# A change to a kernel

A Trainium2 kernel in raw Bass. Each change is traced through the code before it is run; then its result is given, and at the end why.

## The inputs

From the reference program:

~~~python
D_MODEL = 1024
BATCH = 1
SEQ = 512
DEPTH = 2
DEC_BATCH = 1
DEC_SEQ = 32
PAST_LEN = 256
CHUNK = 64
N_A_LAYERS = DEPTH // 2
N_B_LAYERS = DEPTH - N_A_LAYERS
CONV_CH = D_MODEL
CONV_WIDTH = 31
N_HEADS = 16
QK_NOPE = 64
QK_ROPE = 32
V_HEAD = 64
KV_LORA = 256
Q_LORA = 512
ROPE_THETA = 10000.0
QBLOCK = 128
NORM_EPS = 1e-6
ATTN_SCALE = 1.0 / math.sqrt(QK_NOPE + QK_ROPE)
kernel_name = 'yoco_conformer_conv_mla_stream_step'
_drawn_inputs = setup_inputs
def setup_inputs(seed: int = 0) -> dict:
    key = jax.random.key(seed)
    ks = jax.random.split(key, 24)
    f32 = jnp.float32
    nrm = lambda k, shape, fan: jax.random.normal(k, shape, f32) * (fan ** -0.5)
    gain = lambda k, shape: 1.0 + 0.05 * jax.random.normal(k, shape, f32)
    small = lambda k, shape: 0.02 * jax.random.normal(k, shape, f32)
    return {
        'x_prompt': jax.random.normal(ks[0], (BATCH, SEQ, D_MODEL), f32),
        'x_sample': jax.random.normal(ks[1], (DEC_BATCH, DEC_SEQ, D_MODEL), f32),
        'state_conv': jax.random.normal(ks[2], (N_A_LAYERS, DEC_BATCH, CONV_WIDTH - 1, CONV_CH), f32),
        'cache_kv_latent': jax.random.normal(ks[3], (DEC_BATCH, PAST_LEN, KV_LORA), f32),
        'cache_k_rope': jax.random.normal(ks[4], (DEC_BATCH, PAST_LEN, QK_ROPE), f32),
        'g_pre': gain(ks[5], (DEPTH, D_MODEL)),
        'g_post': gain(ks[6], (DEPTH, D_MODEL)),
        'w_a_in': nrm(ks[7], (N_A_LAYERS, D_MODEL, 3 * CONV_CH), D_MODEL),
        'w_a_dw': nrm(ks[8], (N_A_LAYERS, CONV_WIDTH, CONV_CH), CONV_WIDTH),
        'b_a_dw': small(ks[9], (N_A_LAYERS, CONV_CH)),
        'g_a_ln': gain(ks[10], (N_A_LAYERS, CONV_CH)),
        'b_a_ln': small(ks[11], (N_A_LAYERS, CONV_CH)),
        'w_a_out': nrm(ks[12], (N_A_LAYERS, CONV_CH, D_MODEL), CONV_CH),
        'g_kv_in': gain(ks[13], (D_MODEL,)),
        'w_kv_a': nrm(ks[14], (D_MODEL, KV_LORA + QK_ROPE), D_MODEL),
        'g_kv_a': gain(ks[15], (KV_LORA,)),
        'w_kv_b': nrm(ks[16], (KV_LORA, N_HEADS * (QK_NOPE + V_HEAD)), KV_LORA),
        'w_b_in': nrm(ks[17], (N_B_LAYERS, D_MODEL, Q_LORA + N_HEADS * V_HEAD), D_MODEL),
        'g_q_a': gain(ks[18], (N_B_LAYERS, Q_LORA)),
        'w_q_b': nrm(ks[19], (N_B_LAYERS, Q_LORA, N_HEADS * (QK_NOPE + QK_ROPE)), Q_LORA),
        'w_b_out': nrm(ks[20], (N_B_LAYERS, N_HEADS * V_HEAD, D_MODEL), N_HEADS * V_HEAD),
    }
def setup_inputs(seed=0):
    import zlib
    import numpy as np
    out = dict(_drawn_inputs(seed))
    spreads = {}
    factors = {}
    for name, (base, spread) in spreads.items():
        noise = np.random.default_rng([zlib.crc32(name.encode()), seed]).standard_normal(out[name].shape)
        drawn = base * np.exp(spread * noise) if base else spread * noise
        out[name] = __import__('jax').numpy.asarray(drawn.astype(out[name].dtype))
    for name, factor in factors.items():
        out[name] = (out[name] * factor).astype(out[name].dtype)
    return out
~~~

## The kernel

This version passes the check below. Parts that the changes do not touch are left out, as marked.

~~~python
from contextlib import ExitStack
import concourse.bass as bass
from concourse import mybir
F32 = mybir.dt.float32
F32R = mybir.dt.float32r
BF16 = mybir.dt.bfloat16
ALU = mybir.AluOpType
ACT = mybir.ActivationFunctionType
AX_X = mybir.AxisListType.X
P = 128
D = 1024
KD = D // P
SEQ, DEC, PAST = 512, 32, 256
T = SEQ + DEC
HB = T // 2
NB = 2
LORA = 256
KL = LORA // P
QL = 512
KQ = QL // P
HEADS, NOPE, ROPE, VH = 16, 64, 32, 64
# ... lines 22 to 24 left out
SKEYS = KEYS - SEQ
WIDTH = 31
HIST = WIDTH - 1
VCOLS = HIST + SEQ + HIST + DEC
CCOLS = VCOLS - HIST
# ... lines 30 to 32 left out
NEG = -1e30
STAGES = 5
RING = 16
POOL_TAPS = 7
PADDS = POOL_TAPS - 1
LAST_DVE_TAPS, PE_TAPS = 13, 10
# ... lines 39 to 44 stand in the diff
U_Q = U_KV + KD
U_Z = U_Q + KD
U_G = U_Z + 2 * KD
GU = KQ + KL
U_BO = U_G + NG * GU
UNITS = U_BO + 2 * KD
# ... lines 51 to 94 left out
V_BDW = V_DW + 8 * WIDTH
# ... lines 96 to 113 left out
def build(nc, x_t, state_t, ckv_t, ckr_t, w_in, w_ao, w_kv, w_bi, w_qb, w_kb, w_bo, vecs_d, cc_d, ss_d, krs_d,
          y_out, conv_out, c_out, kr_out):
    ctx = ExitStack()
    with ctx:
        def sem(name):
            return ctx.enter_context(nc.semaphore(name))
        def keep(name, shape, dt=F32, side="left"):
            return ctx.enter_context(nc.sbuf_tensor(name, shape, dt, side=side))
        def region(side, *specs):
            st = ExitStack()
            return st, [st.enter_context(nc.sbuf_tensor(n, s, d, side=side)) for n, s, d in specs]
        xT = keep("xT", [P, KD, T])
        zs = keep("zs", [P, KD, T])
# ... lines 127 to 133 left out
        ones = keep("ones", [P, P])
        warm = keep("warm", [1, 1])
        mean_b = keep("mean_b", [P, T])
        rstd_b = keep("rstd_b", [P, T])
        var_b = keep("var_b", [P, T])
        early = keep("early", [1, P], BF16)
        neg = keep("neg", [1, CHUNK], BF16)
        negmax = keep("negmax", [P, 2, 2])
        rowmax = keep("rowmax", [P, 2, 2])
        rowsum = keep("rowsum", [P, 2, 2])
        rinv = keep("rinv", [P, 2, 2])
        sq = keep("sq", [P, 4, HB], F32, "right")
# ... lines 146 to 155 stand in the diff
        c_hi = keep("c_hi", [P, KL, KEYS], F32R, "right")
        c_lo = keep("c_lo", [P, KL, KEYS], F32R, "right")
        right, (qa, cf, kr_ps) = region("right", ("qa", [P, KQ, T], F32), ("cf", [P, KL, KEYS], F32),
                                        ("kr_ps", [2 * ROPE, HB], F32))
        right.close()
        left.close()
        left, (kT, probs, qT, vt, ident) = region(
# ... lines 163 to 165 left out
        right, (pT, rope_a, rope_r) = region(
            "right", ("pT", [P, 2, 512], F32), ("rope_a", [P, 2, HB], F32), ("rope_r", [P, 2, T], F32))
        right.close()
        left.close()
        right, (fsq,) = region("right", ("fsq", [P, NB, 6, HB], F32))
        right.close()
        left, (o_hi, o_lo, btop_hi, btop_lo) = region(
            "left", ("o_hi", [P, KD, T], F32R), ("o_lo", [P, KD, T], F32R),
            ("btop_hi", [P, 8, 512], F32R), ("btop_lo", [P, 8, 512], F32R))
        left.close()
# ... lines 176 to 181 stand in the diff
        stage_in = [sem(f"stage_in{i}") for i in range(STAGES)]
        conv_out_done, rope_moved, krows_in, outs_done = (
            sem("conv_out_done"), sem("rope_moved"), sem("krows_in"), sem("outs_done"))
# ... lines 185 to 191 stand in the diff
        p_evac, psq_done, c_hi_done, qn_hi_done = sem("p_evac"), sem("psq_done"), sem("c_hi_done"), sem("qn_hi_done")
        g_evac_act, exp_done, pt_evac_act = sem("g_evac_act"), sem("exp_done"), sem("pt_evac_act")
        oo_hi, f_evac, fsq_done = sem("oo_hi"), sem("f_evac"), sem("fsq_done")
        const_set, dve_self, var_done, rstd_done = sem("const_set"), sem("dve_self"), sem("var_done"), sem("rstd_done")
        scaled = sem("scaled")
        u_full, u_lo = sem("u_full"), sem("u_lo")
        tap_done, y_ready = sem("tap_done"), sem("y_ready")
        ln_norm, yz_full = sem("ln_norm"), sem("yz_full")
        h_done, xn_full, xn_lo_dve = sem("h_done"), sem("xn_full"), sem("xn_lo_dve")
        xsum_done = sem("xsum_done")
        osum_done, hsum_done, qsum_done, fsum_done = sem("osum_done"), sem("hsum_done"), sem("qsum_done"), sem("fsum_done")
        kr_done, c_full, qn_full = sem("kr_done"), sem("c_full"), sem("qn_full")
        g_evac_dve, rope_done, max_done, prob_done, pt_evac_dve, att_done = (
            sem("g_evac_dve"), sem("rope_done"), sem("max_done"), sem("prob_done"), sem("pt_evac_dve"), sem("att_done"))
        oo_lo, y_done = sem("oo_lo"), sem("y_done")
        pool_self, y_done_pool = sem("pool_self"), sem("y_done_pool")
        pool_set, lo_done, v_done, padd_done = sem("pool_set"), sem("lo_done"), sem("v_done"), sem("padd_done")
        yz_lo, xn_lo, c_lo_done, qn_lo_done = sem("yz_lo"), sem("xn_lo"), sem("c_lo_done"), sem("qn_lo_done")
        xstat_done, mt_done, ystat_done, ymean_done, o_done, ostat_done, hstat_done = (
            sem("xstat_done"), sem("mt_done"), sem("ystat_done"), sem("ymean_done"), sem("o_done"), sem("ostat_done"), sem("hstat_done"))
        ptap_done = sem("ptap_done")
        p_done, pstat_done, g_done = sem("p_done"), sem("pstat_done"), sem("g_done")
        scores_done, pt_done, pv_done, f_done, fstat_done = (
            sem("scores_done"), sem("pt_done"), sem("pv_done"), sem("f_done"), sem("fstat_done"))
        def blk(b):
# ... lines 217 to 222 stand in the diff
            n = unit_cols(u)
            if u >= U_G:
                m = u - U_G
                if m < NG * GU + KD:
                    return rlow_hi[:, m % 8, 0:n], rlow_lo[:, m % 8, 0:n]
                return btop_hi[:, m % 8, 0:n], btop_lo[:, m % 8, 0:n]
            s = u % RING
            if s < 8:
                return rlow_hi[:, s, 0:n], rlow_lo[:, s, 0:n]
            return rtop_hi[:, s - 8, 0:n], rtop_lo[:, s - 8, 0:n]
        def wait_slot(act, u):
            if u < RING:
                return
            if u < U_KV:
                act.wait_ge(mt_done, 3 * (u // 8 - 1))
            elif u < U_Q:
                act.wait_ge(o_done, 12)
            elif u < U_Z:
# ... lines 241 to 263 left out
        def scale_unit(dve, u):
# ... lines 265 to 267 left out
            nc.vector.tensor_scalar(raw, raw, vecs[:, gain:gain + 1], None, ALU.mult).then_inc(scaled, 1)
        def hi(act, u):
            act.wait_ge(stage_in[u % STAGES], 16 * (u // STAGES + 1))
            wait_slot(act, u)
            if unit_gain(u) is not None:
                act.wait_ge(scaled, u - U_KV + 1)
            nc.scalar.activation(slot(u)[0], stage[:, u % STAGES, 0:unit_cols(u)], ACT.Copy).then_inc(hi_done, 1)
        def lo(pool, u):
            pool.wait_ge(hi_done, u + 1)
            h, l = slot(u)
            nc.gpsimd.tensor_tensor(l, stage[:, u % STAGES, 0:unit_cols(u)], h.bitcast(F32),
                                    ALU.subtract).then_inc(lo_done, 1)
        def ready(pe, u):
            pe.wait_ge(lo_done, u + 1)
        def mm3(out, w, xh, xl, start, stop):
            wh, wl = w
            nc.tensor.matmul(out, wh, xh, start=start, stop=False)
            nc.tensor.matmul(out, wh, xl, start=False, stop=False)
            return nc.tensor.matmul(out, wl, xh, start=False, stop=stop)
        def cols(w, c, n=P):
            return w[0][:, c:c + n], w[1][:, c:c + n]
        block = ctx.enter_context(nc.Block())
        @block.sync
        def _(sp):
# ... lines 292 to 304 left out
            sp.dma_start(state[:], state_t).then_inc(state_in, 16)
            for j in range(KD):
                for u in range(8 * (j + 1), 8 * (j + 2)):
                    load(u)
                sp.wait_ge(v_done, j + 1)
                sp.dma_start(conv_out[:, j, 0:HIST], v[:, j % 2, SEQ:SEQ + HIST]).then_inc(conv_out_done, 16)
                sp.dma_start(conv_out[:, j, HIST:2 * HIST], v[:, j % 2, VCOLS - HIST:VCOLS]).then_inc(conv_out_done, 16)
# ... lines 312 to 333 left out
            for g in range(NG):
# ... lines 335 to 340 left out
                if g:
                    first = U_G + GU * (g + 1)
# ... lines 343 to 354 left out
            sp.wait_ge(conv_out_done, 32 * KD)
        @block.scalar
        def _(act):
# ... lines 358 to 365 left out
            def sqrt_of(n, b=None):
                s = slice(0, T) if b is None else blk(b)
                act.wait_ge(var_done, n + 1)
                nc.scalar.activation(var_b[:, s], var_b[:, s], ACT.Sqrt).then_inc(sqrt_done, 1)
            for n in range(4):
                xsquare(n)
            hi(act, 0)
            hi(act, 1)
# ... lines 374 to 376 left out
            hi(act, 2)
            hi(act, 3)
            xsquare(6)
            xsquare(7)
            for n in range(2 * KD):
                b, k = divmod(n, KD)
                act.wait_ge(u_full, n + 1)
                nc.scalar.activation(act_hi[:, k, blk(b)], y[:, k, blk(b)], ACT.Copy).then_inc(uhi_done, 1)
                if n < 4:
                    hi(act, 4 + n)
                if n >= KD:
                    hi(act, n)
                if n == 6:
                    sqrt_of(N_IN + 1, 1)
# ... lines 391 to 397 stand in the diff
                act.wait_ge(v_done, j + 1)
                if i >= PRODS:
                    act.wait_ge(padd_done, PADDS * j + max(1, i - PRODS))
                elif j:
# ... lines 402 to 449 stand in the diff
            def evac_o(n):
                b, m = divmod(n, KD)
                act.wait_ge(o_done, n + 1)
                nc.scalar.activation(y[:, m, blk(b)], ps[:, n % 4, 0:HB], ACT.Square).then_inc(osq_done, 1)
                nc.scalar.activation(zs[:, m, blk(b)], ps[:, n % 4, 0:HB], ACT.Copy).then_inc(o_evac, 1)
            def split_yz(n):
                b, k = divmod(n, KD)
                act.wait_ge(yz_full, n + 1)
                nc.scalar.activation(act_hi[:, k, blk(b)], y[:, k, blk(b)], ACT.Copy).then_inc(yz_hi, 1)
# ... lines 459 to 465 stand in the diff
                nc.scalar.activation(y[:, k, blk(b)], y[:, k, blk(b)], ACT.Silu, bias=vecs[:, V_BLN + k:V_BLN + k + 1],
                                     scale=vecs[:, V_GLN + k:V_GLN + k + 1]).then_inc(ln_silu, 1)
                if n >= 1:
                    split_yz(n - 1)
                if n in AO_AFTER:
                    hi(act, U_AO + KD + AO_AFTER.index(n))
# ... lines 472 to 478 left out
            def xn_split(n):
                b, m = divmod(n, KD)
                act.wait_ge(xn_full, n + 1)
                nc.scalar.activation(act_hi[:, m, blk(b)], zs[:, m, blk(b)], ACT.Copy).then_inc(xn_hi, 1)
            def evac_p(p):
                kind, m, b = TASKS3[p]
                src = ps[:, p % 4, 0:HB]
                act.wait_ge(p_done, p + 1)
                if kind == "z":
                    nc.scalar.activation(zs[:, m, blk(b)], src, ACT.Silu).then_inc(p_evac, 1)
                elif kind == "q":
                    nc.scalar.activation(y[:, KL + m, blk(b)], src, ACT.Square).then_inc(psq_done, 1)
                    nc.scalar.activation(qa[:, m, blk(b)], src, ACT.Copy).then_inc(p_evac, 1)
                elif m < KL:
                    nc.scalar.activation(y[:, m, blk(b)], src, ACT.Square).then_inc(psq_done, 1)
                    nc.scalar.activation(cf[:, m, blk(b)], src, ACT.Copy).then_inc(p_evac, 1)
                else:
                    if b:
                        act.wait_ge(kr_done, 1)
                    nc.scalar.activation(kr_ps[:], ps[0:2 * ROPE, p % 4, 0:HB], ACT.Copy).then_inc(p_evac, 1)
# ... lines 499 to 542 left out
            for k in range(KL):
                nc.scalar.activation(c_hi[:, k, T:KEYS], cf[:, k, T:KEYS], ACT.Copy).then_inc(c_hi_done, 1)
# ... lines 545 to 552 left out
            for p in range(ZTASK, len(TASKS3)):
# ... lines 554 to 560 left out
                if C_AT <= i < C_AT + KL:
                    k = i - C_AT
                    act.wait_ge(c_full, k + 1)
                    nc.scalar.activation(c_hi[:, k, 0:T], cf[:, k, 0:T], ACT.Copy).then_inc(c_hi_done, 1)
                if Q_AT <= i < Q_AT + KQ:
                    k = i - Q_AT
                    act.wait_ge(qn_full, k + 1)
                    nc.scalar.activation(qn_hi[:, k, :], qa[:, k, :], ACT.Copy).then_inc(qn_hi_done, 1)
            def gevac(n):
# ... lines 570 to 573 left out
                bank = task_bank(n)
# ... lines 575 to 602 left out
            def pt_evac(i):
# ... lines 604 to 606 left out
                nc.scalar.activation(pT[:, 0, 0:n], ps[:, 4, 0:n], ACT.Copy).then_inc(pt_evac_act, 1)
# ... lines 608 to 617 left out
            def oo_split(n):
                b, k = divmod(n, KD)
                nc.scalar.activation(o_hi[:, k, blk(b)], zs[:, k, blk(b)], ACT.Copy).then_inc(oo_hi, 1)
            def evac_f(n):
# ... lines 622 to 625 left out
                nc.scalar.activation(fsq[:, b, m if m < 6 else m - 4, :], ps[:, n % 4, 0:HB], ACT.Square).then_inc(fsq_done, 1)
                nc.scalar.activation(zs[:, m, blk(b)], ps[:, n % 4, 0:HB], ACT.Copy,
# ... lines 628 to 631 left out
            for i in range(KD):
                hi(act, U_BO + KD + i)
# ... lines 634 to 637 left out
            sqrt_of(N_F + 1, 1)
        @block.vector
        def _(dve):
            self_count = [0]
            def link(ins):
# ... lines 643 to 648 stand in the diff
            nc.vector.memset(ones[:], 1.0).then_inc(const_set, 1)
            def fold(sums, more, got, count, done, after=0):
                dve.wait_ge(got, count)
                if after:
                    dve.wait_ge(done, after)
                nc.vector.tensor_tensor(sums, sums, more, ALU.add).then_inc(done, 1)
            def variance(n, src, count, b=None):
                s = slice(0, T) if b is None else blk(b)
                dst = var_b[:, s] if b is not None else two(var_b[:])
                nc.vector.tensor_scalar(dst, src, 1.0 / count, EPS, ALU.mult, ALU.add).then_inc(var_done, 1)
            def inverse(n, dst, b=None):
                s = slice(0, T) if b is None else blk(b)
                dve.wait_ge(sqrt_done, n + 1)
                nc.vector.reciprocal(dst[:, s], var_b[:, s]).then_inc(rstd_done, 1)
                dve.wait_ge(rstd_done, n + 1)
            def xfold(b, i):
                if i < 4:
                    fold(y[:, 0:2, blk(b)], y[:, 2 * i:2 * i + 2, blk(b)], xsq_done, 4 * b + i + 1, xsum_done,
# ... lines 667 to 674 left out
            def u_split(n):
                b, k = divmod(n, KD)
                dve.wait_ge(uhi_done, n + 1)
                nc.vector.tensor_tensor(act_lo[:, k, blk(b)], y[:, k, blk(b)], act_hi[:, k, blk(b)].bitcast(F32),
                                        ALU.subtract).then_inc(u_lo, 1)
            dve.wait_ge(vecs_in, 16)
            for n in range(2 * KD):
# ... lines 682 to 688 left out
                if n == 6:
                    dve.wait_ge(xstat_done, 2)
                    variance(N_IN + 1, ps[:, 5, 0:HB], D, 1)
                if n == KD:
                    inverse(N_IN + 1, rstd_b, 1)
                nc.vector.scalar_tensor_tensor(out=y[:, k, blk(b)], in0=xT[:, k, blk(b)],
                                               scalar=vecs[:, V_PRE0 + k:V_PRE0 + k + 1],
                                               in1=rstd_b[:, blk(b)], op0=ALU.mult, op1=ALU.mult).then_inc(u_full, 1)
# ... lines 697 to 709 stand in the diff
                        ins = nc.vector.tensor_scalar(dst, src, tap, vecs[:, V_BDW + j:V_BDW + j + 1], ALU.mult, ALU.add)
                    elif w == 1:
                        ins = nc.vector.tensor_scalar(dst, src, tap, None, ALU.mult)
                    else:
                        dve.wait_ge(tap_done, taps_issued - 1)
                        ins = nc.vector.scalar_tensor_tensor(out=dst, in0=src, scalar=tap, in1=dst,
                                                             op0=ALU.mult, op1=ALU.add)
# ... lines 717 to 731 stand in the diff
                    dve.wait_ge(tap_done, taps_issued)
                    dve.wait_ge(ptap_done, 1)
                    nc.vector.tensor_tensor(y[:, j, 0:SEQ], outs[0], ps[:, 0, 0:SEQ], ALU.add)
                    ins = nc.vector.tensor_tensor(y[:, j, SEQ:T], outs[1], ps[:, 1, 0:DEC], ALU.add)
                ins.then_inc(y_ready, 1)
# ... lines 737 to 748 stand in the diff
            def centre(n):
                b, k = divmod(n, KD)
                return link(nc.vector.tensor_tensor(y[:, k, blk(b)], y[:, k, blk(b)], mean_b[:, blk(b)], ALU.subtract))
            def gate(n):
                b, k = divmod(n, KD)
                dve.wait_ge(ln_silu, n + 1)
                dve.wait_ge(gate_done, k + 1)
                nc.vector.tensor_tensor(y[:, k, blk(b)], y[:, k, blk(b)], zs[:, k, blk(b)], ALU.mult).then_inc(yz_full, 1)
# ... lines 757 to 760 left out
            for n in range(2 * KD):
# ... lines 762 to 766 left out
                nc.vector.tensor_tensor(y[:, k, blk(b)], y[:, k, blk(b)], rstd_b[:, blk(b)], ALU.mult).then_inc(ln_norm, 1)
# ... lines 768 to 771 left out
            def residual(b, gain, evacuated, count, done, between=None):
# ... lines 773 to 778 left out
                for m in range(KD):
                    following = scale(m + 1) if m + 1 < KD else 0
                    dve.wait_ge(dve_self, scaled_at)
                    nc.vector.tensor_tensor(xT[:, m, blk(b)], xT[:, m, blk(b)], zs[:, m, blk(b)], ALU.add).then_inc(done, 1)
# ... lines 783 to 785 left out
            def rotate_keys(b):
# ... lines 787 to 789 left out
                dst = kr[2 * ROPE:3 * ROPE, blk(b)]
# ... lines 791 to 794 left out
                nc.vector.tensor_tensor(dst, dst, tmp, ALU.add).then_inc(kr_done, 1)
# ... lines 796 to 810 left out
            for b in range(NB):
# ... lines 812 to 832 left out
                for m in range(KD):
                    nc.vector.tensor_tensor(zs[:, m, blk(b)], xT[:, m, blk(b)], mean_b[:, blk(b)], ALU.mult).then_inc(xn_full, 1)
# ... lines 835 to 868 left out
            for k in range(KL):
                nc.vector.scalar_tensor_tensor(out=cf[:, k, 0:T], in0=cf[:, k, 0:T], scalar=vecs[:, V_KVA + k:V_KVA + k + 1],
                                               in1=rstd_b[:], op0=ALU.mult, op1=ALU.mult).then_inc(c_full, 1)
# ... lines 872 to 875 left out
            for k in range(KQ):
                nc.vector.scalar_tensor_tensor(out=qa[:, k, :], in0=qa[:, k, :], scalar=vecs[:, V_QA + k:V_QA + k + 1],
                                               in1=rstd_b[:], op0=ALU.mult, op1=ALU.mult).then_inc(qn_full, 1)
            def gevac(n):
# ... lines 880 to 883 left out
                bank = task_bank(n)
                dve.wait_ge(g_done, n + 1)
                if kind == "rope":
                    src = ps[:, bank, 0:HB]
# ... lines 888 to 895 left out
                    nc.vector.tensor_tensor(rope_r[:, g % 2, blk(half)], rope_a[:, 0, :], rope_a[:, 1, :],
                                            ALU.add).then_inc(rope_done, 1)
# ... lines 898 to 909 left out
            def maxima(i):
# ... lines 911 to 918 left out
                nc.vector.tensor_scalar(negmax[:, i % 2, 0:heads], rowmax[:, i % 2, 0:heads], -SCALE, None,
                                        ALU.mult).then_inc(max_done, 1)
# ... lines 921 to 941 left out
            def gated(i):
                g, s = divmod(i, NS)
                dve.wait_ge(pv_done, i + 1)
                if s < 8:
                    m, q = 2 * g + s // 4, P * (s % 4)
                    nc.vector.tensor_tensor(zs[:, m, q:q + P], ps[:, out_bank(i), 0:P], zs[:, m, q:q + P], ALU.mult).then_inc(att_done, 1)
                else:
                    dst = zs[:, 2 * g:2 * g + 2, SEQ:T]
                    nc.vector.tensor_tensor(dst, ps[:, out_bank(i), 0:2 * DEC].rearrange("p (m q) -> p m q", m=2), dst,
                                            ALU.mult).then_inc(att_done, 1)
# ... lines 952 to 969 left out
            for n in range(2 * KD):
                b, k = divmod(n, KD)
                dve.wait_ge(oo_hi, n + 1)
                nc.vector.tensor_tensor(o_lo[:, k, blk(b)], zs[:, k, blk(b)], o_hi[:, k, blk(b)].bitcast(F32),
                                        ALU.subtract).then_inc(oo_lo, 1)
            for b, more, count in ((0, 2, 4), (1, 2, 8), (0, 4, 10), (0, 2, 12)):
                fold(fsq[:, b, 0:2, :], fsq[:, b, more:more + 2, :], fsq_done, count, fsum_done, {10: 1, 12: 3}.get(count, 0))
            for b in range(NB):
                dve.wait_ge(fstat_done, b + 1)
                variance(N_F + b, ps[:, 4 + b, 0:HB], D, b)
                inverse(N_F + b, rstd_b, b)
                dve.wait_ge(f_evac, (12, 16)[b])
                for m in range(POOL_FINAL + 1):
                    if m < POOL_FINAL:
                        at = link(nc.vector.tensor_tensor(zs[:, m, blk(b)], zs[:, m, blk(b)], rstd_b[:, blk(b)], ALU.mult))
                    if m:
                        dve.wait_ge(dve_self, before)
                        nc.vector.tensor_tensor(xT[:, m - 1, blk(b)], xT[:, m - 1, blk(b)], zs[:, m - 1, blk(b)],
                                                ALU.add).then_inc(y_done, 1)
                    before = at
                if b == 0:
# ... lines 991 to 1034 stand in the diff
            for n in range(2 * KD):
                b, k = divmod(n, KD)
                rest(y[:, k, blk(b)], act_hi[:, k, blk(b)], act_lo[:, k, blk(b)], n + 1, yz_lo, yz_hi)
                if n + 1 in AO_AFTER:
                    lo(pool, U_AO + KD + AO_AFTER.index(n + 1))
            def xn_rest(n):
                b, m = divmod(n, KD)
                rest(zs[:, m, blk(b)], act_hi[:, m, blk(b)], act_lo[:, m, blk(b)], n + 1, xn_lo, xn_hi)
            for u in range(U_KV, U_KV + 7):
                lo(pool, u)
            for n in range(0, KD, 2):
                xn_rest(n)
            for u in range(U_KV + 7, U_Z):
                lo(pool, u)
            for n in range(KD, 2 * KD, 2):
                xn_rest(n)
            for k in range(KL):
                rest(cf[:, k, T:KEYS], c_hi[:, k, T:KEYS], c_lo[:, k, T:KEYS], k + 1, c_lo_done, c_hi_done)
# ... lines 1053 to 1073 left out
            for b in range(NB):
                pool.wait_ge(rstd_done, N_F + b + 1)
                pool.wait_ge(f_evac, (12, 16)[b])
                for m in range(POOL_FINAL, KD):
                    nc.gpsimd.tensor_tensor(zs[:, m, blk(b)], zs[:, m, blk(b)], rstd_b[:, blk(b)],
                                            ALU.mult).then_inc(pool_self, 1)
                    if m > POOL_FINAL:
                        pool.wait_ge(pool_self, (KD - POOL_FINAL) * b + m - POOL_FINAL)
                        nc.gpsimd.tensor_tensor(xT[:, m - 1, blk(b)], xT[:, m - 1, blk(b)], zs[:, m - 1, blk(b)],
                                                ALU.add).then_inc(y_done_pool, 1)
                pool.wait_ge(pool_self, (KD - POOL_FINAL) * (b + 1))
                nc.gpsimd.tensor_tensor(xT[:, KD - 1, blk(b)], xT[:, KD - 1, blk(b)], zs[:, KD - 1, blk(b)],
                                        ALU.add).then_inc(y_done_pool, 1)
        @block.tensor
        def _(pe):
            def sums(bank, src, k, done=None):
                ins = nc.tensor.matmul(ps[:, bank, 0:HB], ones[:], src, start=k == 0, stop=k == KD - 1)
                if done is not None:
                    ins.then_inc(done, 1)
            pe.wait_ge(const_set, 1)
            def xstat(b):
# ... lines 1095 to 1108 stand in the diff
                        for k in range(KD):
                            if b == 0:
                                ready(pe, k)
                                if k == 4:
# ... lines 1113 to 1138 stand in the diff
                first, last = i == 0, i == PE_TAPS - 1
                nc.tensor.matmul(ps[:, 0, 0:SEQ], diags[i], v[:, (KD - 1) % 2, w:w + SEQ], start=first, stop=last)
# ... lines 1141 to 1148 stand in the diff
                        ready(pe, units + k)
                    if fresh is not None:
                        fresh(k)
                    last = mm3(ps[:, bank, 0:HB], cols(slot(units + k), P * m), act_hi[:, k, blk(b)],
                               act_lo[:, k, blk(b)], k == 0, k == KD - 1)
                    if stats is not None and k == KD // 2 - 1:
                        stats()
                return last
            def square_sums(bank, src, tiles=2):
                for i in range(tiles):
                    last = nc.tensor.matmul(ps[:, bank, 0:HB], ones[:], src[:, i, :], start=i == 0, stop=i == tiles - 1)
                return last
            def ostat(b):
                pe.wait_ge(osum_done, 3 * (b + 1))
                square_sums(4 + b, y[:, 0:2, blk(b)]).then_inc(ostat_done, 1)
# ... lines 1164 to 1170 stand in the diff
                    last = product(m, U_AO, m, 0, [k])
                    if k == KD - 1:
                        last.then_inc(o_done, 1)
            for n in range(4, 2 * KD):
                b, m = divmod(n, KD)
# ... lines 1176 to 1178 left out
                product(n % 4, U_AO + 8 * (m // 4), m % 4, b, range(KD),
                        {KD: lambda: ostat(0), KD + 4: lambda: hstat(0)}.get(n)).then_inc(o_done, 1)
            def cstat():
                pe.wait_ge(psq_done, 2 * KL + KQ)
                for b in range(NB):
                    last = square_sums(4 + b, y[:, 0:KL, blk(b)], KL)
                last.then_inc(pstat_done, 1)
            def qstat():
                pe.wait_ge(qsum_done, 2)
                for b in range(NB):
                    last = square_sums(6 + b, y[:, KL:KL + 2, blk(b)])
                last.then_inc(pstat_done, 1)
            for p, (kind, m, b) in enumerate(TASKS3):
# ... lines 1192 to 1195 left out
                units, col = {"kv": (U_KV, m), "q": (U_Q, m), "z": (U_Z + 8 * (m // 4), m % 4)}[kind]
# ... lines 1197 to 1211 left out
            def gtask(n):
                g, i = divmod(n, NTASK)
                kind, m, half, _ = GTASKS[i]
                bank = task_bank(n)
# ... lines 1216 to 1249 left out
            def scores(i):
# ... lines 1251 to 1259 left out
                if s < 8:
                    q, n = P * (s % 4), P * (s % 4 + 1)
                    for e in range(2):
                        h = GH * (g % 2) + 2 * (s // 4) + e
                        bank = 2 * (i % 2) + e
# ... lines 1265 to 1363 left out
def kernel(x_prompt, x_sample, state_conv, cache_kv_latent, cache_k_rope,
# ... lines 1365 to 1410 left out
    outs = {"y_out": (P, KD, T), "conv_out": (P, KD, 2 * HIST), "c_out": (P, KL, T), "kr_out": (ROPE, T)}
# ... lines 1412 to 1422 left out
~~~

## The check

Each version is built for the chip and then run in the instruction-level simulator with its race detector on. The run must end, and the outputs must be finite and agree with the reference within bounds. A version can fail by a data race, a semaphore race, a deadlock, NaN or inf, wrong values, a read of memory that it has not written, or a refusal by the build. The simulator fills memory that was never written with NaN and refuses most reads of bytes that still belong to an earlier tile.

## Change 1, to the kernel above

~~~diff
--- before.py
+++ after.py
@@ -39,6 +39,10 @@
 def tap_split(j):
     return (LAST_DVE_TAPS, LAST_DVE_TAPS + PE_TAPS) if j == KD - 1 else (WIDTH - POOL_TAPS, WIDTH - POOL_TAPS)
 PRODS = 4
+GLU_AHEAD = 6
+YMEAN, YSQ = (2, 3), (7, 4)
+def folds(j):
+    return 2 * j
 U_IN = 0
 U_AO = U_IN + 8 * KD
 U_KV = U_AO + 2 * KD
@@ -146,10 +150,10 @@
         left, (act_hi, act_lo, rtop_hi, rtop_lo) = region(
             "left", ("act_hi", [P, KD, T], F32R), ("act_lo", [P, KD, T], F32R),
             ("rtop_hi", [P, 8, 512], F32R), ("rtop_lo", [P, 8, 512], F32R))
-        right, (y, v, sig, a_sb, prod, part, acc, state) = region(
+        right, (y, v, sig, prod, part, ysums, state) = region(
             "right", ("y", [P, KD, T], F32), ("v", [P, 2, VCOLS], F32), ("sig", [P, T], F32),
-            ("a_sb", [P, T], F32), ("prod", [P, PRODS, CCOLS], F32), ("part", [P, 2, CCOLS], F32),
-            ("acc", [P, 2, CCOLS], F32), ("state", [P, KD, HIST], F32))
+            ("prod", [P, PRODS, CCOLS], F32), ("part", [P, 2, CCOLS], F32),
+            ("ysums", [P, 2, T], F32), ("state", [P, KD, HIST], F32))
         right.close()
         qn_hi = keep("qn_hi", [P, KQ, T], F32R, "right")
         qn_lo = keep("qn_lo", [P, KQ, T], F32R, "right")
@@ -176,6 +180,8 @@
         diags = [cc[:, P * i:P * i + P] for i in range(4)] + [kr[:, P * i:P * i + P] for i in range(6)]
         eye = mean_b[:, 0:P]
         ps = ctx.enter_context(nc.psum_tensor("ps", [P, 8, 512], F32))
+        flat = ps[:].rearrange("p b n -> p (b n)")
+        acc = [flat[:, 4 * 512 + CCOLS * i:4 * 512 + CCOLS * i + CCOLS] for i in range(2)]
         x_in = [sem(f"x_in{i}") for i in range(4)]
         vecs_in, tables_in, state_in = sem("vecs_in"), sem("tables_in"), sem("state_in")
         cache_in, c_stored = sem("cache_in"), sem("c_stored")
@@ -185,7 +191,9 @@
         hi_done = sem("hi_done")
         xsq_done, uhi_done = sem("xsq_done"), sem("uhi_done")
         sqrt_done = sem("sqrt_done")
-        mt_evac, prod_done, ysq_done, gate_done = sem("mt_evac"), sem("prod_done"), sem("ysq_done"), sem("gate_done")
+        sig_done, z_evac, prod_done, ysq_done, gate_done = (
+            sem("sig_done"), sem("z_evac"), sem("prod_done"), sem("ysq_done"), sem("gate_done"))
+        state_put, fold_done = sem("state_put"), sem("fold_done")
         diag_done = sem("diag_done")
         ln_silu, yz_hi = sem("ln_silu"), sem("yz_hi")
         o_evac, osq_done, hsq_done, xn_hi = sem("o_evac"), sem("osq_done"), sem("hsq_done"), sem("xn_hi")
@@ -217,6 +225,10 @@
             return slice(b * HB, (b + 1) * HB)
         def pair(b0):
             return ps[:, b0:b0 + 2, 0:HB]
+        def joined(q):
+            return flat[:, 1024 * q + 512 - HB:1024 * q + 512 + HB]
+        def half_of(q, b):
+            return ps[:, 2 * q + b, 512 - HB:512] if b == 0 else ps[:, 2 * q + b, 0:HB]
         def two(ap):
             return ap.rearrange("p (b t) -> p b t", b=NB)
         def slot(u):
@@ -391,7 +403,7 @@
             def ysquare(j):
                 act.wait_ge(y_ready, j + 1)
                 if j >= 2:
-                    act.wait_ge(ystat_done, j - 1)
+                    act.wait_ge(fold_done, folds(max(1, j - 2)))
                 nc.scalar.activation(sq[:, 2 * (j % 2):2 * (j % 2) + 2, :], two(y[:, j, :]), ACT.Square).then_inc(ysq_done, 1)
             def tap_product(j, i):
                 w, after = tap_split(j)[1] + i, i + PRODS
@@ -402,48 +414,56 @@
                     act.wait_ge(padd_done, PADDS * (j - 1) + (after if after < POOL_TAPS else max(1, i)))
                 nc.scalar.activation(prod[:, i % PRODS, :], v[:, j % 2, w:w + CCOLS], ACT.Copy,
                                      scale=vecs[:, V_DW + WIDTH * j + w:V_DW + WIDTH * j + w + 1]).then_inc(prod_done, 1)
-            for j in range(KD):
-                nxt = 8 * (j + 1)
-                act.wait_ge(mt_done, 3 * j + 1)
-                if j >= 1:
-                    act.wait_ge(v_done, j)
-                nc.scalar.activation(two(sig[:]), pair(2 * ((3 * j) % 2)), ACT.Sigmoid).then_inc(mt_evac, 1)
-                def copy_a():
-                    act.wait_ge(mt_done, 3 * j + 2)
-                    nc.scalar.activation(two(a_sb[:]), pair(2 * ((3 * j + 1) % 2)), ACT.Copy).then_inc(mt_evac, 1)
-                if j == 0:
-                    copy_a()
-                else:
-                    for u in range(4):
-                        hi(act, nxt + u)
+            act.wait_ge(state_in, 16)
+            for j in range(KD + 1):
+                nxt, c = 8 * (j + 1), j - 1
+                taps = WIDTH - tap_split(c)[1] if c >= 0 else 0
+                def products(*which):
+                    for i in which:
+                        if i < taps:
+                            tap_product(c, i)
+                def units(*which):
+                    for i in which:
+                        if j < KD:
+                            hi(act, nxt + i)
+                products(0, 1)
+                if j < KD:
+                    if j >= 2:
+                        act.wait_ge(y_ready, j - 1)
+                    nc.scalar.activation(v[:, j % 2, HIST + SEQ:2 * HIST + SEQ], state[:, j, :], ACT.Copy).then_inc(state_put, 1)
+                units(0, 1)
+                products(2)
+                units(2)
+                products(3)
+                units(3)
+                if j < KD:
+                    act.wait_ge(mt_done, 3 * j + 1)
+                    if j >= 1:
+                        act.wait_ge(v_done, j)
+                    nc.scalar.activation(sig[:], joined((3 * j) % 2), ACT.Sigmoid).then_inc(sig_done, 1)
                 if j >= 2:
                     ysquare(j - 2)
-                if j > 0:
-                    copy_a()
-                if j == 1:
-                    for i in range(4):
-                        hi(act, nxt + 4 + i)
-                for i in range(WIDTH - tap_split(j)[1]):
-                    if i < 4 and 2 <= j < KD - 1:
-                        hi(act, nxt + 4 + i)
-                    tap_product(j, i)
-                    if i == 3:
-                        act.wait_ge(mt_done, 3 * j + 3)
-                        nc.scalar.activation(two(zs[:, j, :]), pair(2 * ((3 * j + 2) % 2)), ACT.Copy).then_inc(mt_evac, 1)
+                units(4)
+                products(4)
+                units(5)
+                products(5)
+                units(6)
+                products(6)
+                units(7)
+                products(7)
                 if j == KD - 3:
                     act.wait_ge(pool_set, 2)
                     for i in range(PE_TAPS):
                         col = V_DW + WIDTH * (KD - 1) + LAST_DVE_TAPS + i
                         nc.scalar.activation(diags[i], eye, ACT.Copy, scale=vecs[:, col:col + 1]).then_inc(diag_done, 1)
-            ysquare(KD - 2)
-            act.wait_ge(mt_evac, 3 * KD)
-            hi(act, U_AO + 4)
+                if j < KD:
+                    act.wait_ge(mt_done, 3 * j + 3)
+                    nc.scalar.activation(zs[:, j, :], joined((3 * j + 2) % 2), ACT.Copy).then_inc(z_evac, 1)
+            act.wait_ge(z_evac, KD)
             for j in range(KD):
                 nc.scalar.activation(zs[:, j, :], zs[:, j, :], ACT.Silu).then_inc(gate_done, 1)
-            for u in range(U_AO + 5, U_AO + 7):
-                hi(act, u)
             load_table(ACT.Sqrt)
-            act.wait_ge(ystat_done, KD - 2)
+            act.wait_ge(fold_done, folds(KD - 3))
             act.wait_ge(y_ready, KD)
             for b in range(NB):
                 nc.scalar.activation(sq[:, 2 + b, :], y[:, KD - 1, blk(b)], ACT.Square).then_inc(ysq_done, 1)
@@ -459,7 +479,6 @@
             for b in range(NB):
                 sqrt_of(N_LN + b, b)
             load_table(ACT.Silu)
-            hi(act, U_AO + 7)
             for n in range(2 * KD):
                 b, k = divmod(n, KD)
                 act.wait_ge(ln_norm, n + 1)
@@ -643,6 +662,7 @@
                 self_count[0] += 1
                 ins.then_inc(dve_self, 1)
                 return self_count[0]
+            nc.vector.memset(v[:, :, 0:HIST], 0.0)
             nc.vector.memset(neg[:], NEG)
             nc.vector.memset(early[:, CHUNK:P], 0.0)
             nc.vector.memset(early[:, 0:CHUNK], 1.0)
@@ -697,13 +717,32 @@
                 if n:
                     u_split(n - 1)
             u_split(2 * KD - 1)
+            def glu(j):
+                a = joined((3 * j + 1) % 2)
+                dve.wait_ge(sig_done, j + 1)
+                dve.wait_ge(mt_done, 3 * j + 2)
+                if j >= 2:
+                    dve.wait_ge(conv_out_done, 32 * (j - 1))
+                    dve.wait_ge(y_ready, j - 1)
+                nc.vector.tensor_tensor(v[:, j % 2, HIST:HIST + SEQ], a[:, 0:SEQ], sig[:, 0:SEQ], ALU.mult)
+                nc.vector.tensor_tensor(v[:, j % 2, 2 * HIST + SEQ:VCOLS], a[:, SEQ:T], sig[:, SEQ:T],
+                                        ALU.mult).then_inc(v_done, 1)
+            def finish(out, a, b):
+                nc.vector.tensor_tensor(out[0], a[:, 0:SEQ], b[:, 0:SEQ], ALU.add)
+                return nc.vector.tensor_tensor(out[1], a[:, SEQ + HIST:CCOLS], b[:, SEQ + HIST:CCOLS], ALU.add)
             taps_issued = 0
+            glu(0)
             for j in range(KD):
+                last = j == KD - 1
+                taps = tap_split(j)[0]
                 dve.wait_ge(v_done, j + 1)
+                dve.wait_ge(state_put, j + 1)
                 if j:
                     dve.wait_ge(y_ready, j)
-                for w in range(tap_split(j)[0]):
-                    dst = acc[:, w % 2, :]
+                for w in range(taps):
+                    if w == taps - GLU_AHEAD and not last:
+                        glu(j + 1)
+                    dst = acc[w % 2]
                     src = v[:, j % 2, w:w + CCOLS]
                     tap = vecs[:, V_DW + WIDTH * j + w:V_DW + WIDTH * j + w + 1]
                     if w == 0:
@@ -717,15 +756,13 @@
                     ins.then_inc(tap_done, 1)
                     taps_issued += 1
                 dve.wait_ge(tap_done, taps_issued)
-                nc.vector.tensor_tensor(acc[:, 0, :], acc[:, 0, :], acc[:, 1, :], ALU.add).then_inc(tap_done, 1)
+                dve.wait_ge(padd_done, PADDS * j + WIDTH - tap_split(j)[1] - 1)
+                rest = part[:, j % 2, :]
+                finish((rest[:, 0:SEQ], rest[:, SEQ + HIST:CCOLS]), acc[1], rest).then_inc(tap_done, 1)
                 taps_issued += 1
                 dve.wait_ge(tap_done, taps_issued)
-                dve.wait_ge(padd_done, PADDS * j + WIDTH - tap_split(j)[1] - 1)
-                last = j == KD - 1
-                outs = (acc[:, 0, 0:SEQ], acc[:, 0, SEQ + HIST:CCOLS]) if last else (y[:, j, 0:SEQ], y[:, j, SEQ:T])
-                nc.vector.tensor_tensor(outs[0], acc[:, 0, 0:SEQ], part[:, j % 2, 0:SEQ], ALU.add)
-                ins = nc.vector.tensor_tensor(outs[1], acc[:, 0, SEQ + HIST:CCOLS], part[:, j % 2, SEQ + HIST:CCOLS],
-                                              ALU.add)
+                outs = (rest[:, 0:SEQ], rest[:, SEQ + HIST:CCOLS]) if last else (y[:, j, 0:SEQ], y[:, j, SEQ:T])
+                ins = finish(outs, acc[0], rest)
                 if last:
                     ins.then_inc(tap_done, 1)
                     taps_issued += 1
@@ -737,12 +774,12 @@
             def moments(b):
                 s = blk(b)
                 dve.wait_ge(ymean_done, b + 1)
-                n = link(nc.vector.tensor_scalar(mean_b[:, s], ps[:, 4 + b, 0:HB], 1.0 / D, None, ALU.mult))
+                n = link(nc.vector.tensor_scalar(mean_b[:, s], ps[:, YMEAN[b], 0:HB], 1.0 / D, None, ALU.mult))
                 dve.wait_ge(dve_self, n)
                 n = link(nc.vector.tensor_tensor(rstd_b[:, s], mean_b[:, s], mean_b[:, s], ALU.mult))
                 dve.wait_ge(dve_self, n)
-                dve.wait_ge(ystat_done, KD + b)
-                n = link(nc.vector.scalar_tensor_tensor(out=var_b[:, s], in0=ps[:, 6 + b, 0:HB], scalar=1.0 / D,
+                dve.wait_ge(ystat_done, b + 1)
+                n = link(nc.vector.scalar_tensor_tensor(out=var_b[:, s], in0=ps[:, YSQ[b], 0:HB], scalar=1.0 / D,
                                                         in1=rstd_b[:, s], op0=ALU.mult, op1=ALU.subtract))
                 dve.wait_ge(dve_self, n)
                 nc.vector.tensor_scalar(var_b[:, s], var_b[:, s], 0.0, EPS, ALU.max, ALU.add).then_inc(var_done, 1)
@@ -991,44 +1028,63 @@
                     fold(fsq[:, 1, 0:2, :], fsq[:, 1, 4:6, :], fsq_done, 14, fsum_done, 2)
         @block.gpsimd
         def _(pool):
-            nc.gpsimd.memset(v[:, :, 0:HIST], 0.0)
             nc.gpsimd.memset(eye, 0.0).then_inc(pool_set, 1)
             pool.wait_ge(pool_set, 1)
             nc.gpsimd.affine_select(out=eye, in_=eye, compare_op=ALU.not_equal, fill=1.0, base=0,
                                     pattern=[[-1, P]], channel_multiplier=1).then_inc(pool_set, 1)
             for u in range(2 * KD):
                 lo(pool, u)
-            pool.wait_ge(state_in, 16)
-            for j in range(KD):
-                nxt = 8 * (j + 1)
-                last = j == KD - 1
-                if 0 < j < KD - 1:
-                    for u in range(4):
-                        lo(pool, nxt + u)
-                if j >= 2:
+            def tap_add(j, i):
+                p = part[:, j % 2, :]
+                if i == 1 and j >= 2:
                     pool.wait_ge(y_ready, j - 1)
-                    pool.wait_ge(conv_out_done, 32 * (j - 1))
-                nc.gpsimd.tensor_copy(v[:, j % 2, HIST + SEQ:2 * HIST + SEQ], state[:, j, :])
-                pool.wait_ge(mt_evac, 3 * j + 2)
-                nc.gpsimd.tensor_tensor(v[:, j % 2, HIST:HIST + SEQ], a_sb[:, 0:SEQ], sig[:, 0:SEQ], ALU.mult)
-                nc.gpsimd.tensor_tensor(v[:, j % 2, 2 * HIST + SEQ:VCOLS], a_sb[:, SEQ:T], sig[:, SEQ:T],
-                                        ALU.mult).then_inc(v_done, 1)
-                if j == 1:
-                    for i in range(4):
-                        lo(pool, nxt + 4 + i)
-                elif j > 1 and not last:
-                    lo(pool, nxt + 4)
-                for i in range(1, WIDTH - tap_split(j)[1]):
-                    if i < 4 and 2 <= j < KD - 1:
-                        lo(pool, nxt + 4 + i)
-                    pool.wait_ge(prod_done, POOL_TAPS * j + i + 1)
-                    p = part[:, j % 2, :]
-                    if i >= 2:
-                        pool.wait_ge(padd_done, PADDS * j + i - 1)
-                    nc.gpsimd.tensor_tensor(p, prod[:, i % PRODS, :], prod[:, 0, :] if i == 1 else p,
-                                            ALU.add).then_inc(padd_done, 1)
-            for u in range(U_AO, U_AO + KD):
-                lo(pool, u)
+                pool.wait_ge(prod_done, POOL_TAPS * j + i + 1)
+                if i >= 2:
+                    pool.wait_ge(padd_done, PADDS * j + i - 1)
+                nc.gpsimd.tensor_tensor(p, prod[:, i % PRODS, :], prod[:, 0, :] if i == 1 else p,
+                                        ALU.add).then_inc(padd_done, 1)
+            def fold(j, squares):
+                n = folds(j)
+                sums = ysums[:, squares, :]
+                new = sq[:, 2 * (j % 2):2 * (j % 2) + 2, :] if squares else y[:, j, :]
+                old = sums if j > 1 else sq[:, 0:2, :] if squares else y[:, 0, :]
+                if squares:
+                    pool.wait_ge(ysq_done, j + 1)
+                    new, sums = new, two(sums)
+                    old = two(old) if j > 1 else old
+                else:
+                    pool.wait_ge(y_ready, j + 1)
+                if n > 2:
+                    pool.wait_ge(fold_done, n - 2)
+                nc.gpsimd.tensor_tensor(sums, new, old, ALU.add).then_inc(fold_done, 1)
+            for j in range(KD + 1):
+                nxt, c = 8 * (j + 1), j - 1
+                adds = WIDTH - tap_split(c)[1] if c >= 0 else 0
+                def units(*which):
+                    for i in which:
+                        if j < KD:
+                            lo(pool, nxt + i)
+                def add(i):
+                    if i < adds:
+                        tap_add(c, i)
+                units(0)
+                add(1)
+                units(1)
+                add(2)
+                units(2)
+                add(3)
+                units(3, 4)
+                add(4)
+                if j >= 3:
+                    fold(j - 2, 0)
+                units(5)
+                add(5)
+                if j >= 3:
+                    fold(j - 2, 1)
+                units(6)
+                add(6)
+                units(7)
+                add(7)
             def rest(full, half, low, n, done, got):
                 pool.wait_ge(got, n)
                 nc.gpsimd.tensor_tensor(low, full, half.bitcast(F32), ALU.subtract).then_inc(done, 1)
@@ -1095,14 +1151,6 @@
                 pe.wait_ge(xsum_done, 4 * (b + 1))
                 nc.tensor.matmul(ps[:, 4 + b, 0:HB], ones[:], y[:, 0, blk(b)], start=True, stop=True).then_inc(xstat_done, 1)
             xstat(0)
-            def ystats(j):
-                last = j == KD - 1
-                pe.wait_ge(y_ready, j + 1)
-                for b in range(NB):
-                    sums(4 + b, y[:, j, blk(b)], j, ymean_done if last else None)
-                for b in range(NB):
-                    pe.wait_ge(ysq_done, j + 1 + (b if last else 0))
-                    sums(6 + b, sq[:, 2 * (j % 2) + b, :], j, ystat_done if b or last else None)
             for j in range(KD):
                 if j == 0:
                     for b in range(NB):
@@ -1113,26 +1161,28 @@
                                     xstat(1)
                             pe.wait_ge(u_lo, KD * b + k + 1)
                             for t in range(2):
-                                last = mm3(ps[:, 2 * t + b, 0:HB], cols(slot(k), P * t), act_hi[:, k, blk(b)],
+                                last = mm3(half_of(t, b), cols(slot(k), P * t), act_hi[:, k, blk(b)],
                                            act_lo[:, k, blk(b)], k == 0, k == KD - 1)
                                 if b and k == KD - 1:
                                     last.then_inc(mt_done, 1)
                 for i in range(2 if j == 0 else 0, 3):
                     t = 3 * j + i
-                    if t >= 2:
-                        pe.wait_ge(mt_evac, t - 1)
+                    if i == 0:
+                        pe.wait_ge(v_done, j)
+                    elif i == 1:
+                        pe.wait_ge(z_evac, j)
+                    else:
+                        pe.wait_ge(sig_done, j + 1)
                     for k in range(KD):
                         if i == 0:
                             ready(pe, 8 * j + k)
                         w = cols(slot(8 * j + k), P * i)
                         for b in range(NB):
-                            last = mm3(ps[:, 2 * (t % 2) + b, 0:HB], w, act_hi[:, k, blk(b)], act_lo[:, k, blk(b)],
+                            last = mm3(half_of(t % 2, b), w, act_hi[:, k, blk(b)], act_lo[:, k, blk(b)],
                                        k == 0, k == KD - 1)
                     last.then_inc(mt_done, 1)
-                if j >= 2:
-                    ystats(j - 2)
-            pe.wait_ge(mt_evac, 3 * KD - 1)
             pe.wait_ge(v_done, KD)
+            pe.wait_ge(state_put, KD)
             pe.wait_ge(diag_done, PE_TAPS)
             for i in range(PE_TAPS):
                 w = LAST_DVE_TAPS + i
@@ -1141,8 +1191,20 @@
                 ins = nc.tensor.matmul(ps[:, 1, 0:DEC], diags[i], v[:, (KD - 1) % 2, w + SEQ + HIST:w + CCOLS],
                                        start=first, stop=last)
             ins.then_inc(ptap_done, 1)
-            ystats(KD - 2)
-            ystats(KD - 1)
+            def ysum(bank, src, first):
+                return nc.tensor.matmul(ps[:, bank, 0:HB], ones[:], src, start=first, stop=not first)
+            pe.wait_ge(z_evac, KD)
+            pe.wait_ge(fold_done, folds(KD - 2))
+            for b in range(NB):
+                ysum(YMEAN[b], ysums[:, 0, blk(b)], True)
+            ysum(YSQ[0], ysums[:, 1, blk(0)], True)
+            pe.wait_ge(y_ready, KD)
+            for b in range(NB):
+                ysum(YMEAN[b], y[:, KD - 1, blk(b)], False).then_inc(ymean_done, 1)
+            ysum(YSQ[1], ysums[:, 1, blk(1)], True)
+            for b in range(NB):
+                pe.wait_ge(ysq_done, KD + b)
+                ysum(YSQ[b], sq[:, 2 + b, :], False).then_inc(ystat_done, 1)
             def product(bank, units, m, b, kts, stats=None, fresh=None):
                 for k in kts:
                     if m == 0 and b == 0:
@@ -1164,7 +1226,6 @@
             def hstat(b):
                 pe.wait_ge(hsum_done, 3 * (b + 1))
                 square_sums(6 + b, y[:, 0:2, blk(b)]).then_inc(hstat_done, 1)
-            pe.wait_ge(mt_evac, 3 * KD)
             for k in range(KD):
                 pe.wait_ge(yz_lo, k + 1)
                 for m in range(4):
~~~

### Trace

1. Hunks in order.
 - Constants: GLU_AHEAD = 6, YMEAN banks (2, 3), YSQ banks (7, 4), `folds(j)`.
 - Right region: `a_sb` and the SBUF `acc` go, `ysums` [P,2,T] comes.
 - `acc` becomes two 574-column windows of `flat` in PSUM.
 - Semaphores: `mt_evac` is replaced by `sig_done`, `z_evac`; `state_put`, `fold_done` are new.
 - `joined`, `half_of`: new layout of the GLU products.
 - ACT: ysquare's wait; the main loop now runs `range(KD + 1)`, with `units`, `products`, the state copy, sig and z evacuation; separate `hi` calls for U_AO+4..7 are removed.
 - DVE: memset of v history, `glu`, `finish`, moved taps, moments' banks.
 - Pool: new loop with `units`, `add`, `fold`; v writes removed.
 - PE: waits, half_of, `ystats` removed, `ysum` added, the `mt_evac` waits removed.

2. Geometry. HB = 272, T = 544, VCOLS = 604, CCOLS = 574. `joined(0)` is flat 240..783: bank 0 columns 240..511 and bank 1 columns 0..271, matching `half_of`. acc[0] is flat 2048..2621 (bank 4, bank 5 columns 0..61); acc[1] is 2622..3195 (bank 5, bank 6 up to column 123). Each half_of output stays in one bank, as a matmul needs.

3. Operand legality on DVE. The Trainium skill's PSUM page allows at most one PSUM tensor input per VectorE instruction. Tap: in0 is v (SBUF), in1 is acc (PSUM). `finish`: acc in PSUM, rest in SBUF. `glu`: `a` in PSUM, `sig` in SBUF. Each has one, and writes to PSUM are fp32. GpSimd's `fold` touches only ysums, sq and y, all in SBUF.

4. Do the DVE taps chain safely? Tap w waits `tap_done, taps_issued - 1`, so tap w-2 on the same acc is complete. Before the first `finish` all taps are waited for, and `padd_done` is 6j+6 (49 at j=7, where 42+7 adds exist). The second finish waits the first. Tap 0 of the next channel has `dve.wait_ge(y_ready, j)`. Ordered.

5. Is the v slot free for its writers? The state copy writes columns 542..571; the stores read 512..541 and 574..603, so they are disjoint. It waits `y_ready, j - 1`. `glu` writes 30..541 and 572..603 and waits `conv_out_done, 32 * (j - 1)` and `y_ready, j - 1`. ACT products read the state columns after `v_done`, which follows `sig_done`, incremented by an ACT instruction later than the copy. The chain closes it.

6. Deadlock question, channel 1: glu(1) at DVE w = 18 needs sig_done 2 and mt_done 5. PE gives mt 4 after v_done 1, and mt 5 after z_evac 1, from the end of ACT iteration 0. ACT iteration 1 needs v_done 1 for products, which glu(0) gave. No cycle there; a middle trip j=4 repeats it with counts shifted.

7. Weight units on ACT. Before the loop: hi(0), hi(1), hi(2), hi(3), then `if n < 4: hi(act, 4 + n)` gives 4..7, and `if n >= KD: hi(act, n)` gives 8..15. Units 0..15 are done, hi_done = 16. The old loop issued nothing at j = 0: its first block was in the `else` of `if j == 0`, its second in `if j == 1`, its third under `2 <= j`. So 16..23 came at j = 1.

8. The new loop has `nxt = 8 * (j + 1)` and `if j < KD: hi(act, nxt + i)`, with no exclusion of j = 0. At j = 0, nxt = 8, so units(0,1), (2), (3), (4)..(7) issue hi(8)..hi(15) a second time. At j = 1 they issue 16..23, and at j = 7 64..71, replacing the removed U_AO calls. Only the first trip is surplus.

9. Does Pool do the same? `for u in range(2 * KD): lo(pool, u)` is kept and covers 0..15. The new Pool loop's `units` also guards only `j < KD`; j = 0 issues lo(8)..lo(15) again. The removed `if 0 < j < KD - 1` had kept j = 0 out.

10. Is something holding the second lo(8) after the second hi(8)? lo waits `hi_done, u + 1` = 9. hi_done was already 9 after the first hi(8), and Pool's own first lo(15) required 16. The second hi(8) makes it 17. So Pool may read slot 8, `rtop_hi[:, 0]`, while ACT rewrites it. ACT's duplicate hi waits stage_in[3] >= 32, already met, and `wait_slot` returns at once for u < RING. Nothing orders the two: a write and a read of the same SBUF bytes on two engines.

11. PE side. Channel 1 waits `ready(pe, 8 + k)`, lo_done 9..16, satisfied by the first pass, and v_done 1. v_done 1 follows sig_done 1, but the duplicate hi(12)..hi(15) are issued after the sigmoid. PE can therefore read slots 12..15 while ACT and Pool rewrite them.

12. Stage buffers. Unit 8 used stage 3; after the original pass that buffer is meant for unit 13 (13 % 5 = 3). The duplicate hi(8) would thus copy other weights into slot 8 once unit 13 has landed. `load`'s own waits are left out. The surplus counts also put later `lo` waits eight increments early: lo(16) waits 17, which the second hi(8) meets before hi(16) has run.

13. Remaining places. Final statistics: YMEAN banks 2, 3 wait `z_evac, KD`; bank 4 is written after `y_ready, KD`, when the acc reads are over. ystat_done reaches 2, and moments wait b+1. fold counts: j = 2..6 make 2·5 = 10 in the Pool loop up to iteration 8 (fold(6)), with fold(1) coming at iteration 3 first: 12 = folds(6). `fold_done, folds(KD - 2)` = 12 is reached. These hold.

14. Weighing. The duplicate passes of step 10 are unordered on every schedule by the semaphore counts, early in the channel loop. No wait there blocks, so the run gets that far without a hang, and the wrong weights of step 12 would only be seen in the outputs at the end. The forecast is a data race on the split weight slots.

Verdict before the run: it fails with a data race (chance of passing: 4 in 100).

### Result

The version failed with a data race.

~~~text
RaceCondition: Single-core race (core 0)
WRITE(rtop_hi) without proper synchronization with prior op READ(rtop_hi) which is Pool instruction #19, but this WRITE is only synchronized with Pool instructions through #18.
Prior Instruction I-3676 :  PL TensorTensor wait:S[hi_done]>=12 out=[dt.float32r@rtop_lo_set+1536:[[4096, 128], [1, 384]]] in=[dt.float32@stage_set+512:[[2560, 128], [1, 384]], dt.float32@rtop_hi_set+1536:[[4096, 128], [1, 384]]] op=AluOpType.subtract  update:S[lo_done]++1
Current Instruction I-569 : ACT Activation wait:S[stage_in1]>=48 out=[dt.float32r@rtop_hi_set+1536:[[4096, 128], [1, 384]]] in=[dt.float32@stage_set+512:[[2560, 128], [1, 384]], 0, 1, 0] func=ActivationFunctionType.Copy  update:S[hi_done]++1
~~~

## Trying a fix

Steps 8 to 10 found it. `stage_in1>=48` and `rtop_hi` offset 1536 (3 × 512) identify `hi(act, 11)` reissued at j = 0; `hi_done>=12` identifies Pool's `lo` of unit 11. Both `units` helpers must skip j = 0, since units 8..15 are already split.

~~~diff
--- before.py
+++ after.py
@@ -425,5 +425,5 @@
                 def units(*which):
                     for i in which:
-                        if j < KD:
+                        if 0 < j < KD:
                             hi(act, nxt + i)
                 products(0, 1)
@@ -1063,5 +1063,5 @@
                 def units(*which):
                     for i in which:
-                        if j < KD:
+                        if 0 < j < KD:
                             lo(pool, nxt + i)
                 def add(i):
~~~

Each of units 0..71 is now split once and in order by both engines, so `hi_done` and `lo_done` again equal the unit count, and slots 8..15 are rewritten only after `mt_done` frees them. Trips 1 to 7 keep units 16..71 inside the loop. The main remaining risk is hidden: `ysums` likely shares bytes with the later `cf`, whose cache load and its waits are left out. The printed counts of folds, taps and PSUM banks fit. Chance of passing: 84 in 100.

The patched version passed the check.

The pass confirms that the surplus trip was the fault and that 16..71 can stay in the loop. It shows no race between `ysums` and the later `cf`, a risk that the printed code could not settle because the lines are left out; the patched version was not run on a chip. The patch cures the fault and gives up nothing of the change. The two guards ran together, so neither is proven alone, and the printed code shows no third place to mend.

## Why change 1 failed

The rule, from the message, is that a write needs ordering after an earlier read of the same bytes by another engine. Before the change, the `else` of `if j == 0` on ACT, `0 < j < KD - 1` on Pool and, for the other units, further tests such as `if j == 1` and `2 <= j < KD - 1` kept trip 0 from issuing units.

Sync through #18 fits knowledge up to `lo(10)`, gained through the loads; that is only likely, since the body of `load` is left out.

A chip would be harmed (not run): `hi(13)` had already waited for unit 13, so the second `hi(8)` copies stage 3 when unit 8 is gone, and PE multiplies channel 1 by wrong weights. The Trainium skill's overview calls unsynchronised access by two engines a real hazard.

The trace in hindsight. Steps 7 to 10 decided it. Step 10 takes slot 8 and the second `lo`, while the message most likely sets the second `hi(11)` against the first `lo(11)`; the duplicated pass is the same.

Step 12's early `lo(16)`, met by `hi_done` 17, follows from printed lines, and the patched version has neither that nor the stale stage copy.

To carry over. When separate per-trip unit blocks are merged into one helper, list the unit numbers issued on each trip, the first included, and compare them with those issued before, on every engine that splits them. A repeat of a unit that the engine has already issued passes its slot and count waits at once, since these counts only grow.
